# Eleven-stage transformer with FFN, GLA, MLA, conv, differential attention and PEER stages

A Trainium2 kernel in raw Bass, and a series of changes to it. Each change is traced through the code, then its result is given.

The kernel runs eleven stages in order, and each of the five engines walks the same stage list with its own instruction stream. The sync engine streams weights into four slots of `ring`. The tensor engine numbers its PSUM results as units over `psW[u % 3]`, with `unit_full` raised per filled unit and `unit_stored` per evacuated one. In a peer stage the Pool engine gathers eight rows at a time into `row_u` and `row_v`, which reuse `ring`; the vector engine takes dot products into `p_dots`, the scalar engine applies Gelu, and the tensor engine accumulates diagonal-weighted `row_v` rows into `psF`. The counters `dot_done` and `v_used`, both started at `AHEAD`, order the reuse of those rows.

## The inputs

The reference program's inputs, by name, type and shape:

~~~text
x: float32 [1, 256, 1024]
c: float32 [1, 1024]
positions: int32 [1, 256]
cond_w: float32 [2, 1024, 9216]
cond_b: float32 [2, 9216]
norm_g: float32 [2, 3, 2, 1024]
ffn_w_gu: float32 [2, 2, 1024, 5632]
ffn_w_down: float32 [2, 2, 2816, 1024]
gla_w_in: float32 [1, 1024, 3088]
gla_w_gate_up: float32 [1, 16, 512]
gla_b_gate: float32 [1, 512]
gla_g_out: float32 [1, 256]
gla_w_out: float32 [1, 1024, 1024]
kv_g_in: float32 [1024]
kv_cond_w: float32 [1024, 2048]
kv_cond_b: float32 [2048]
mla_w_kv_a: float32 [1024, 320]
mla_g_kv: float32 [256]
mla_w_kv_b: float32 [256, 2048]
mla_w_dq: float32 [1, 1024, 384]
mla_g_q: float32 [1, 384]
mla_w_uq: float32 [1, 384, 1536]
mla_w_out: float32 [1, 1024, 1024]
c_2: float32 [1, 1024]
ada_w_2: float32 [2, 2, 1024, 3072]
ada_b_2: float32 [2, 2, 3072]
ln_g_2: float32 [2, 2, 1024]
ln_b_2: float32 [2, 2, 1024]
conv_w_in_2: float32 [1, 1024, 3072]
conv_w_2: float32 [1, 3, 1024]
conv_w_out_2: float32 [1, 1024, 1024]
attn_w_qkv_2: float32 [1, 1024, 3072]
attn_lambda_2: float32 [1, 4, 64]
attn_subln_g_2: float32 [1, 128]
attn_w_o_2: float32 [1, 1024, 1024]
peer_w_q_2: float32 [2, 1024, 2048]
peer_sub_keys_2: float32 [2, 2, 128, 128]
peer_u_2: float32 [2, 16384, 1024]
peer_v_2: float32 [2, 16384, 1024]
~~~

## The kernel

This version passes the check below. Parts that the changes do not touch are left out, as marked.

~~~python
from contextlib import ExitStack
import numpy as np
import concourse.bass as bass
from concourse import mybir
F32 = mybir.dt.float32
I32 = mybir.dt.int32
U32 = mybir.dt.uint32
ALU = mybir.AluOpType
ACT = mybir.ActivationFunctionType
AX = mybir.AxisListType.X
P = 128
T = 256
TB = T // P
D = 1024
KD = D // P
HALF = 512
FF = 2816
FT = FF // P
EPS = 1e-6
LN_EPS = 1e-5
GH, GDK, GDV, GRANK, GTAU, CH = 4, 128, 256, 16, 16.0, 64
NCH = T // CH
MH, NOPE, ROPE, VH, KVL, QL = 8, 128, 64, 128, 256, 384
THETA = 10000.0
AH, ADH = 8, 64
PH, PK, NK = 8, 16, 128
NSLOT = PH * PK
ALPHA = 4.0 ** 0.25
LAMBDA_INIT = 0.8 - 0.6 * float(np.exp(-0.3))
NEG = -3.0e38
MISC = 13
RING = 4
ARENA = 14608
MRING = 2
GROUP = 8
STAGES = [("ffn", 0), ("gla", 0), ("ffn", 1), ("kv", 0), ("ffn", 2), ("mla", 0), ("ffn", 3),
          ("conv", 0), ("peer", 0), ("attn", 0), ("peer", 1)]
UNITS = {"ffn": 4 + FT, "gla": 4 + 1 + 2 + 2 + 4 + 4 + 2 + 2 + 2 + 2 + 6 + 4 + 4,
         "kv": 4 + 2 + 2 + 4 + 4, "mla": 4 + 2 + 2 + 4 + 2 + 2 + 3 * 8,
         "conv": 4 + 1 + 12, "peer": 4 + 8 + 1 + 8, "attn": 4 + 12 + 8 * 4 + 4}
LOADS = {"ffn": 11 + 6, "gla": 7 + 2, "kv": 3, "mla": 3 + 2, "conv": 6 + 2, "peer": 4, "attn": 6 + 2}
MOD_ROWS = {"kv": 2}
class Turn:
    def __init__(self):
        self.n = 0
    def next(self, k=1):
        self.n += k
        return self.n
class Stage:
    def __init__(self, n, kind, which, unit, load, mod):
        self.n, self.kind, self.which = n, kind, which
        self.u, self.w, self.m = unit, load, mod
        self.mods = 2 * MOD_ROWS.get(kind, 3)
def plan(upto):
    stages, u, w, m = [], 0, 0, 0
    for n, (kind, which) in enumerate(STAGES[:upto]):
        stages.append(Stage(n, kind, which, u, w, m))
        u += UNITS[kind]
        w += LOADS[kind]
        m += stages[-1].mods
    return stages
def build(nc, a, out, upto=len(STAGES)):
    stages = plan(upto)
    with ExitStack() as ctx:
        _program(nc, ctx, a, out, stages)
def _program(nc, ctx, a, out, stages):
    def sb(name, shape, dt=F32):
        return ctx.enter_context(nc.sbuf_tensor(name, shape, dt))
    def sem(name):
        return ctx.enter_context(nc.semaphore(name))
    ring = sb("ring", [P, RING, 4096])
    mring = sb("mring", [P, MRING, 4, HALF])
    macc = sb("macc", [P, 2, HALF])
    brow = sb("brow", [1, 2, HALF])
    M = sb("M", [P, 2, 3, D])
# ... lines 76 to 95 left out
    def view(off, *dims):
        n = int(np.prod(dims))
        assert off + n <= ARENA
        v = arena[:, off:off + n]
        if len(dims) == 2:
            return v.rearrange("p (a b) -> p a b", a=dims[0])
        if len(dims) == 3:
            return v.rearrange("p (a b c) -> p a b c", a=dims[0], b=dims[1])
        return v
# ... lines 105 to 143 left out
    p_sc = view(4096, 16, NK)
    p_oh = view(6144, NSLOT, PK)
    p_sk = view(6144, 2, P)
    p_skT = view(8192, 2, P)
# ... lines 148 to 152 left out
    p_ij = arena[:, 9472:9600].bitcast(U32)
    p_if = view(9600, NSLOT)
    p_e = view(9728, 2, NSLOT)
    p_g = view(9984, TB, NSLOT)
    p_idx = arena[:, 10240:10504].bitcast(U32)
    p_iota = small[:, 48:64]
# ... lines 159 to 161 left out
    p_w = small[:, 112:128].rearrange("p (s n) -> p s n", s=2)
    p_diag = sb("p_diag", [P, GROUP, P])
    p_junk = hT[:].rearrange("p (s a) b -> p s (a b)", s=2)
    zeros = sb("zeros", [P, P])
# ... lines 166 to 169 left out
    psF = ctx.enter_context(nc.psum_tensor("psF", [P, TB, D], F32))
    psW = [ctx.enter_context(nc.psum_tensor(f"psW{i}", [P, HALF], F32)) for i in range(3)]
    psM = ctx.enter_context(nc.psum_tensor("psM", [P, HALF], F32))
    w_loaded = [sem(f"w_loaded{i}") for i in range(RING)]
    w_used = sem("w_used")
    m_loaded = [sem(f"m_loaded{i}") for i in range(MRING)]
    m_used = sem("m_used")
    b_loaded = [sem(f"b_loaded{i}") for i in range(2)]
    g_loaded = [sem(f"g_loaded{i}") for i in range(2)]
    ln_loaded = [sem(f"ln_loaded{i}") for i in range(2)]
    misc_loaded = sem("misc_loaded")
    keys_loaded = sem("keys_loaded")
    m_reduced = sem("m_reduced")
    m_stored = sem("m_stored")
    unit_full = sem("unit_full")
    unit_stored = sem("unit_stored")
    x_ready = sem("x_ready")
    h_ready = sem("h_ready")
    root_ready = sem("root_ready")
    var_ready = sem("var_ready")
    const_ready = sem("const_ready")
    cact_ready = sem("cact_ready")
    gate_ready = sem("gate_ready")
    act_input_ready = sem("act_input_ready")
    act_result_ready = sem("act_result_ready")
    yT_ready = sem("yT_ready")
    att_ready = sem("att_ready")
    dve_step = sem("dve_step")
    act_step = sem("act_step")
    pool_step = sem("pool_step")
    state_ready = sem("state_ready")
    idx_ready = sem("idx_ready")
    u_loaded = [sem(f"u_loaded{i}") for i in range(GROUP)]
    v_loaded = [sem(f"v_loaded{i}") for i in range(GROUP)]
    dot_done = sem("dot_done")
    v_used = sem("v_used")
    AHEAD = 1
    u_free = sem("u_free")
    v_free = sem("v_free")
    w_ready = sem("w_ready")
    gelu_ready = sem("gelu_ready")
    diag_ready = sem("diag_ready")
    stored = sem("stored")
    last = stages[-1]
    def row_u(s):
        return ring[:, s // 4, (s % 4) * D:(s % 4 + 1) * D]
    def row_v(s):
        return ring[:, 2 + s // 4, (s % 4) * D:(s % 4 + 1) * D]
    def cols(w, c0, n):
        return w.rearrange("(k p) n -> p k n", p=P)[:, :, c0:c0 + n]
    def slot(i, k, n):
        return ring[:, i % RING, 0:k * n].rearrange("p (k n) -> p k n", k=k)
    def slot_kv(i, q):
        return ring[:, i % RING, 0:2048].rearrange("p (k q n) -> p k q n", k=2, q=2)[:, :, q, :]
    def stage_loads(st):
        i = st.w
        if st.kind == "ffn":
            gu = a["ffn_w_gu"][st.which // 2, st.which % 2]
            dn = a["ffn_w_down"][st.which // 2, st.which % 2].rearrange("(k p) n -> p k n", p=P)
            for s in range(11):
                yield [(slot(i, KD, HALF)[:, :, 0:256], cols(gu, 256 * s, 256)),
                       (slot(i, KD, HALF)[:, :, 256:512], cols(gu, FF + 256 * s, 256))], st.u + 5 + 2 * s
                i += 1
            for s in range(6):
                k = min(4, FT - 4 * s)
                yield [(slot(i, k, D), dn[:, 4 * s:4 * s + k, :])], None
                i += 1
        elif st.kind == "gla":
            w = a["gla_w_in"][0]
            yield [(slot(i, KD, GRANK), cols(w, 2048, GRANK))], st.u + 4
            for j, (c0, u) in enumerate(((1024, 6), (1536, 10), (2064, 12), (2576, 14), (0, 18), (512, 20))):
                yield [(slot(i + 1 + j, KD, HALF), cols(w, c0, HALF))], st.u + u
# ... lines 242 to 250 left out
        elif st.kind == "mla":
# ... lines 252 to 258 left out
            for j in range(2):
                yield [(slot(i + 3 + j, 4, D), wo[:, 4 * j:4 * j + 4, :])], None
        elif st.kind in ("conv", "attn"):
            w, wo = ((a["conv_w_in_2"][0], a["conv_w_out_2"][0]) if st.kind == "conv"
                     else (a["attn_w_qkv_2"][0], a["attn_w_o_2"][0]))
            wo = wo.rearrange("(k p) n -> p k n", p=P)
            u0 = st.u + (5 if st.kind == "conv" else 4)
            for j in range(6):
                yield [(slot(i + j, KD, HALF), cols(w, HALF * j, HALF))], u0 + 2 * j + 1
            for j in range(2):
                yield [(slot(i + 6 + j, 4, D), wo[:, 4 * j:4 * j + 4, :])], None
        else:
            for j in range(4):
                yield [(slot(i + j, KD, HALF), cols(a["peer_w_q_2"][st.which], HALF * j, HALF))], st.u + 5 + 2 * j
    loads = [l for st in stages for l in stage_loads(st)]
    assert len(loads) == last.w + LOADS[last.kind]
    landed, so_far = [], [0] * RING
    for i, l in enumerate(loads):
        so_far[i % RING] += 16 * len(l[0])
        landed.append(so_far[i % RING])
    outputs = [sum(l[1] is None for l in loads[:i + 1]) for i in range(len(loads))]
    def x_count(n):
        return TB * (1 + sum(s.kind != "kv" for s in stages[:n]))
    def h_count(n):
        return TB * sum(2 if s.kind in ("gla", "attn") else 1 for s in stages[:n])
    def peers(n):
        return sum(s.kind == "peer" for s in stages[:n])
    def slot_free(eng, i):
        if loads[i][1] is None:
            eng.wait_ge(w_used, outputs[i])
        else:
            eng.wait_ge(unit_full, loads[i][1] + 1)
    def output_done(eng, st):
        if st.kind == "peer":
            eng.wait_ge(v_used, AHEAD + TB * NSLOT * peers(st.n + 1))
        else:
            eng.wait_ge(w_used, outputs[st.w + LOADS[st.kind] - 1])
    def mod_source(st):
        n = st.n
        if st.kind == "kv":
            return a["kv_cond_w"], a["kv_cond_b"], 0
        if n < 7:
            layer, s = (0, n) if n < 3 else (1, n - 4)
            return (a["cond_w"][layer][:, 3 * D * s:3 * D * (s + 1)],
                    a["cond_b"][layer][3 * D * s:3 * D * (s + 1)], 0)
        i, m = divmod(n - 7, 2)
        return a["ada_w_2"][i, m], a["ada_b_2"][i, m], 1
    block = ctx.enter_context(nc.Block())
    @block.sync
    def _(sp):
        def fill(i):
            if i >= RING:
                slot_free(sp, i - RING)
            for d, s in loads[i][0]:
                sp.dma_start(d, s).then_inc(w_loaded[i % RING], 16)
        for st in stages:
            for j in range(LOADS[st.kind]):
                if j == 0 and st.n and stages[st.n - 1].kind == "peer":
                    sp.wait_ge(dot_done, AHEAD + peers(st.n) * TB * NSLOT)
                    sp.wait_ge(v_used, AHEAD + peers(st.n) * TB * NSLOT)
                fill(st.w + j)
        sp.wait_ge(x_ready, x_count(len(stages)))
        sp.dma_start(out.rearrange("o (b p) n -> p (o b) n", p=P), x[:]).then_inc(stored, 16)
        sp.wait_ge(stored, 16)
    def pool_peer(pool, st):
        tables = [a[name].rearrange("l e n -> (l e) n") for name in ("peer_u_2", "peer_v_2")]
        for b in range(TB):
            g0 = (st.which * TB + b) * NSLOT
            with pool.Fori(0, NSLOT // (2 * GROUP)) as it:
                for q in range(2):
                    done = it * (2 * GROUP) + (g0 + q * GROUP + AHEAD)
                    pool.wait_ge(idx_ready, it * 2 + (g0 // GROUP + q + 1 + st.which))
                    pool.wait_ge(dot_done, done)
                    pool.sem_inc(u_free, 1)
                    slot_free(pool, st.w + 3)
                    for s in range(GROUP):
                        pool.indirect_dma_start(
                            out=row_u(s), out_offset=None, in_=tables[0],
                            in_offset=bass.IndirectOffsetOnAxis(ap=p_icur[:, q, s:s + 1], axis=0),
                        ).then_inc(u_loaded[s], 16)
                    pool.wait_ge(v_used, done)
                    pool.sem_inc(v_free, 1)
                    slot_free(pool, st.w + 3)
                    for s in range(GROUP):
                        pool.indirect_dma_start(
                            out=row_v(s), out_offset=None, in_=tables[1],
                            in_offset=bass.IndirectOffsetOnAxis(ap=p_icur[:, q, s:s + 1], axis=0),
                        ).then_inc(v_loaded[s], 16)
    @block.gpsimd
    def _(pool):
        chain = Turn()
        def link(ins):
            ins.then_inc(pool_step, 1)
            pool.wait_ge(pool_step, chain.next())
        pool.dma_start(x[:], a["x"].rearrange("o (b p) n -> p (o b) n", p=P)).then_inc(misc_loaded, 16)
        for i, name in enumerate(("c", "c_2")):
            pool.dma_start(cvec[:, i, :], a[name].rearrange("o (p k) -> p (o k)", p=P)).then_inc(misc_loaded, 16)
        pool.dma_start(small[:, 8:10].bitcast(I32), a["positions"].rearrange("o (b p) -> p (o b)", p=P),
                       allow_slow_non_contiguous=True).then_inc(misc_loaded, 16)
        pool.dma_start(g_wup[0:GRANK, :], a["gla_w_gate_up"][0]).then_inc(misc_loaded, 16)
        pool.dma_start(brs, a["gla_b_gate"]).then_inc(misc_loaded, 16)
        pool.dma_start(gout[:], a["gla_g_out"].to_broadcast([P, GDV])).then_inc(misc_loaded, 16)
        pool.dma_start(lamt[:], a["attn_lambda_2"].rearrange("o a b -> o (a b)").to_broadcast([P, 4 * ADH]))\
            .then_inc(misc_loaded, 16)
        def modulation_loads(st):
            w, b, block2 = mod_source(st)
            par = st.n % 2
            if st.n >= 2:
                pool.wait_ge(x_ready, x_count(st.n - 1))
                if stages[st.n - 2].kind == "kv":
                    pool.wait_ge(h_ready, h_count(st.n - 1))
            if block2:
                i, m = divmod(st.n - 7, 2)
                for j, name in enumerate(("ln_g_2", "ln_b_2")):
                    pool.dma_start(ln[:, par, j, :], a[name][i, m:m + 1, :].to_broadcast([P, D]))\
                        .then_inc(ln_loaded[par], 16)
# ... lines 375 to 419 left out
        for st in stages:
            if st.kind == "peer":
                pool.wait_ge(x_ready, x_count(st.n))
                pool.dma_start(p_sk, a["peer_sub_keys_2"][st.which].rearrange("s n d -> n s d"))\
                    .then_inc(keys_loaded, 16)
            if st.n + 1 < len(stages):
                modulation_loads(stages[st.n + 1])
            if st.kind == "peer":
                pool_peer(pool, st)
    @block.tensor
    def _(pe):
        t_h, t_sum, t_dve = Turn(), Turn(), Turn()
        def open_unit(u):
            if u >= 3:
                pe.wait_ge(unit_stored, u - 2)
            return psW[u % 3]
        def have(u):
            pe.wait_ge(unit_stored, u + 1)
        def arrived(i):
            pe.wait_ge(w_loaded[i % RING], landed[i])
        def sum_row(n):
            if n >= 1:
                pe.wait_ge(m_stored, n)
            pe.wait_ge(m_used, 2 * n + 2)
            pe.matmul(psM[:], ones[:], macc[:, n % 2, :], start=True, stop=False)
            pe.wait_ge(b_loaded[n % 2], 16 * (n // 2 + 1))
            pe.matmul(psM[:], ones[0:1, :], brow[:, n % 2, :], start=False, stop=True).then_inc(m_reduced, 1)
        def hook(st, q, of):
            if st.n + 1 < len(stages):
                nx = stages[st.n + 1]
                for j in range(nx.mods * max(q - 1, 0) // of, nx.mods * q // of):
                    sum_row(nx.m + j)
        def transposes(u):
            for b in range(TB):
                pe.wait_ge(h_ready, t_h.next())
                for g in range(2):
                    ps = open_unit(u)
                    for j in range(4):
                        ins = pe.transpose(ps[:, j * P:(j + 1) * P], h[:, b, (4 * g + j) * P:(4 * g + j + 1) * P],
                                           ident[:])
                    ins.then_inc(unit_full, 1)
                    u += 1
            return u
        def by_weights(u, w, rhs, kd, tiles, c0=0):
            for t in range(0, tiles, 2):
                ps = open_unit(u)
                for j in range(2):
                    for k in range(kd):
                        ins = pe.matmul(ps[:, j * T:(j + 1) * T], w[:, k, c0 + (t + j) * P:c0 + (t + j + 1) * P],
                                        rhs[:, k, :], start=(k == 0), stop=(k == kd - 1))
                ins.then_inc(unit_full, 1)
                u += 1
            return u
        def by_tokens(u, w, lhs, kd, n):
            for b in range(TB):
                ps = open_unit(u)
                for k in range(kd):
                    ins = pe.matmul(ps[:, 0:n], lhs[:, k, b * P:(b + 1) * P], w[:, k, 0:n],
                                    start=(k == 0), stop=(k == kd - 1))
                ins.then_inc(unit_full, 1)
                u += 1
            return u
# ... lines 482 to 618 left out
        def mla(st):
# ... lines 620 to 648 left out
            def score(u, b, g):
                n = (b + 1) * P
                ps = open_unit(u)
                for hh in range(2):
                    hd = 2 * g + hh
                    pe.matmul(ps[:, hh * T:hh * T + n], m_qnT[:, hd, b * P:(b + 1) * P], knT[:, hd, 0:n],
                              start=True, stop=False)
                    ins = pe.matmul(ps[:, hh * T:hh * T + n], m_qrT[:, g, b * P:(b + 1) * P], krT[:, hh, 0:n],
                                    start=False, stop=True)
                ins.then_inc(unit_full, 1)
            def turn(u, s, b):
                pe.wait_ge(att_ready, t_sum.next())
                ps = open_unit(u)
                for hh in range(2):
                    for kb in range(b + 1):
                        ins = pe.transpose(ps[:, (2 * hh + kb) * P:(2 * hh + kb + 1) * P],
                                           m_p[:, s % 2, hh, kb * P:(kb + 1) * P], ident[:])
                ins.then_inc(unit_full, 1)
            def value(u, s, b, g):
                have(u - 1)
                ps = open_unit(u)
                for hh in range(2):
                    hd = 2 * g + hh
                    for kb in range(b + 1):
                        ins = pe.matmul(ps[:, hh * P:(hh + 1) * P], vmla[:, kb, hd * P:(hd + 1) * P],
                                        m_pT[:, s % 2, 2 * hh + kb, :], start=(kb == 0), stop=(kb == b))
                ins.then_inc(unit_full, 1)
# ... lines 676 to 681 left out
            project(st, i + 3, hT, KD, 3)
        def conv(st):
            u = transposes(st.u)
            i = st.w
# ... lines 686 to 694 left out
            project(st, i + 6, c_gc, KD, 6)
        def attn(st):
            u = transposes(st.u)
            i = st.w
# ... lines 699 to 737 left out
            project(st, i + 6, hT, KD, 6)
        def peer(st):
            u = transposes(st.u)
            i = st.w
# ... lines 742 to 744 left out
                u = by_weights(u, slot(i + j, KD, HALF), hT, KD, 4)
                hook(st, j, 4)
            pe.wait_ge(keys_loaded, 16 * (st.which + 1))
            ps = open_unit(u)
            for j in range(2):
                ins = pe.transpose(ps[:, j * P:(j + 1) * P], p_sk[:, j, :], ident[:])
            ins.then_inc(unit_full, 1)
            have(u)
            u += 1
            for b in range(TB):
                for g in range(4):
                    ps = open_unit(u)
                    for j in range(4):
                        ins = pe.matmul(ps[:, j * P:(j + 1) * P], p_qT[:, 4 * g + j, b * P:(b + 1) * P],
                                        p_skT[:, j % 2, :], start=True, stop=True)
                    ins.then_inc(unit_full, 1)
                    u += 1
            hook(st, 4, 4)
            for b in range(TB):
                g0 = (st.which * TB + b) * NSLOT
                for f in range(2):
                    pe.matmul(psF[:, b, f * HALF:(f + 1) * HALF], zeros[:], h[:, b, f * HALF:(f + 1) * HALF],
                              start=True, stop=False, skip_group_check=True)
                with pe.Fori(0, NSLOT // (2 * GROUP)) as it:
                    for q in range(2):
                        for s in range(GROUP):
                            pe.wait_ge(v_loaded[s], it * 32 + (g0 // GROUP + q + 1) * 16)
                            pe.wait_ge(diag_ready, it * (2 * GROUP) + (g0 + q * GROUP + s + 1))
                            for f in range(2):
                                ins = pe.matmul(psF[:, b, f * HALF:(f + 1) * HALF], p_diag[:, s, :],
                                                row_v(s)[:, f * HALF:(f + 1) * HALF],
                                                start=False, stop=(s == GROUP - 1), skip_group_check=True)
                            ins.then_inc(v_used, 1)
        pe.sem_inc(v_used, AHEAD)
        pe.wait_ge(const_ready, 1)
        for n in range(stages[0].mods):
            sum_row(n)
        table = {"ffn": ffn, "gla": gla, "kv": kv, "mla": mla, "conv": conv, "attn": attn, "peer": peer}
        for st in stages:
            table[st.kind](st)
    @block.scalar
    def _(act):
        t_step, t_in, t_var = Turn(), Turn(), Turn()
        def link(ins):
            ins.then_inc(act_step, 1)
            act.wait_ge(act_step, t_step.next())
        def full(u):
            act.wait_ge(unit_full, u + 1)
        def have(u):
            act.wait_ge(unit_stored, u + 1)
        def root_mean_square(st, src, b):
            link(act.activation(h[:, b, :], src, ACT.Square, scale=D ** -0.5, accum_out=sums[:, b:b + 1]))
            act.activation(roots[:, b:b + 1], sums[:, b:b + 1], ACT.Sqrt, bias=eps6).then_inc(root_ready, 1)
        def roots_of(src, acc, parts, width, junk):
            for j in range(parts):
                ins = act.activation(junk(j), src(j), ACT.Square, scale=width ** -0.5, accum_out=acc[:, j:j + 1])
            link(ins)
            act.activation(acc[:, 0:parts], acc[:, 0:parts], ACT.Sqrt, bias=eps6).then_inc(act_result_ready, 1)
        def ffn(st):
            u = st.u + 4
            for j in range(FT):
                full(u + j)
                if j >= 2:
                    have(u + j - 2)
                act.activation(sg[:, j % 2, :], psW[(u + j) % 3][:, 0:T], ACT.Silu).then_inc(gate_ready, 1)
        def gla(st):
            for b in range(TB):
# ... lines 812 to 829 left out
        def kv(st):
            for b in range(TB):
                have(st.u + 4 + b)
                roots_of(lambda j: kv_raw[:, b, 0:KVL], stats[:, b:b + 1], 1, KVL,
                         lambda j: h[:, b, 0:KVL])
        def mla(st):
            for b in range(TB):
                have(st.u + 4 + b)
                roots_of(lambda j: m_c[:, b, :], stats[:, b:b + 1], 1, QL,
                         lambda j: h[:, b, 0:QL])
            for s in range(8):
                n = (s // 4 + 1) * P
                act.wait_ge(act_input_ready, t_in.next())
                for hh in range(2):
                    ins = act.activation(m_p[:, s % 2, hh, 0:n], m_p[:, s % 2, hh, 0:n], ACT.Exp,
                                         bias=stats[:, 8 + 4 * (s % 2) + hh:9 + 4 * (s % 2) + hh],
                                         accum_out=stats[:, 10 + 4 * (s % 2) + hh:11 + 4 * (s % 2) + hh])
                ins.then_inc(act_result_ready, 1)
        def conv(st):
            pass
        def attn(st):
            for s in range(16):
                n = (s // 8 + 1) * P
                act.wait_ge(act_input_ready, t_in.next())
                for part in range(2):
                    p = a_p[:, s // 2 % 2, s % 2, part, 0:n]
                    c = 8 + 4 * (s % 2) + part
                    ins = act.activation(p, p, ACT.Exp, bias=stats[:, c:c + 1], accum_out=stats[:, c + 2:c + 3])
                ins.then_inc(act_result_ready, 1)
            act.wait_ge(act_input_ready, t_in.next())
            act.activation(stats[:, 0:16], stats[:, 0:16], ACT.Sqrt, scale=1.0 / (2 * ADH), bias=eps5)\
                .then_inc(act_result_ready, 1)
        def peer(st):
            for b in range(TB):
                act.wait_ge(act_input_ready, t_in.next())
                act.activation(p_if, p_if, ACT.Exp).then_inc(act_result_ready, 1)
            for b in range(TB):
                g0 = (st.which * TB + b) * NSLOT
                with act.Fori(0, NSLOT // (2 * GROUP)) as it:
                    for q in range(2):
                        act.wait_ge(dot_done, it * (2 * GROUP) + (g0 + (q + 1) * GROUP + AHEAD))
                        act.activation(p_gel[:, q, :], p_dots[:, q, :], ACT.Gelu).then_inc(gelu_ready, 1)
        act.wait_ge(misc_loaded, 16 * MISC)
        act.activation(cact[:], cvec[:], ACT.Silu).then_inc(cact_ready, 1)
        act.wait_ge(act_input_ready, t_in.next())
        act.activation(rope[:], rope[:], ACT.Sin).then_inc(act_result_ready, 1)
        act.activation(lam2, lam2, ACT.Exp).then_inc(act_result_ready, 1)
        table = {"ffn": ffn, "gla": gla, "kv": kv, "mla": mla, "conv": conv, "attn": attn, "peer": peer}
        act.wait_ge(const_ready, 1)
        for st in stages:
            if st.n < 7:
                for b in range(TB):
                    act.wait_ge(x_ready, x_count(st.n) - TB + b + 1)
                    root_mean_square(st, x[:, b, :], b)
            table[st.kind](st)
            if st.n < 7 and st.kind != "kv":
                output_done(act, st)
                for b in range(TB):
                    root_mean_square(st, psF[:, b, :], b)
            if st.n >= 7:
                for b in range(TB):
                    act.wait_ge(var_ready, t_var.next())
                    act.activation(roots[:, b:b + 1], lnag[:, b, 1:2], ACT.Sqrt, bias=eps5).then_inc(root_ready, 1)
    @block.vector
    def _(dve):
        t_step, t_act, t_root = Turn(), Turn(), Turn()
        def link(ins):
            ins.then_inc(dve_step, 1)
            dve.wait_ge(dve_step, t_step.next())
        def full(u):
            dve.wait_ge(unit_full, u + 1)
            return psW[u % 3]
        def store(u, dst, src):
            full(u)
            dve.tensor_copy(dst, src).then_inc(unit_stored, 1)
            return u + 1
        def from_act(k=1):
            dve.wait_ge(act_result_ready, t_act.next(k))
# ... lines 908 to 940 left out
        def hook(st, q, of):
            if st.n + 1 < len(stages):
                nx = stages[st.n + 1]
                new = range(nx.mods * q // of, nx.mods * min(q + 1, of) // of)
                summed = range(nx.mods * max(q - 1, 0) // of, nx.mods * q // of)
                for i in range(max(len(new), len(summed))):
                    if i < len(new):
                        accumulate(nx.m + new[i], int(nx.n >= 7))
                    if i < len(summed):
                        store_row(nx, summed[i])
        def store_turned(u):
            for b in range(TB):
                for g in range(2):
                    ps = psW[u % 3][:].rearrange("p (j t) -> p j t", j=4)
                    u = store(u, hT[:, 4 * g:4 * g + 4, b * P:(b + 1) * P], ps)
            return u
# ... lines 957 to 994 left out
        def ffn(st):
            u = store_turned(st.u)
            for j in range(FT):
                ps = full(u)
                dve.wait_ge(gate_ready, t_gate.next())
                dve.tensor_tensor(actT[:, j, :], sg[:, j % 2, :], ps[:, T:2 * T], ALU.mult).then_inc(unit_stored, 1)
                u += 1
                if j % 2:
                    hook(st, j // 2, 11)
            hook(st, 11, 11)
# ... lines 1005 to 1070 left out
        def rotate(dst, src, b, heads, tmp):
            cs = [rope[:, i, b, :].unsqueeze(1).to_broadcast([P, heads, ROPE // 2]) for i in range(2)]
            x1, x2 = src[:, :, 0:ROPE // 2], src[:, :, ROPE // 2:ROPE]
            y1, y2 = dst[:, :, 0:ROPE // 2], dst[:, :, ROPE // 2:ROPE]
            dve.tensor_tensor(y1, x1, cs[0], ALU.mult)
            dve.tensor_tensor(y2, x1, cs[1], ALU.mult)
            dve.tensor_tensor(tmp[:, 0], x2, cs[1], ALU.mult)
            link(dve.tensor_tensor(tmp[:, 1], x2, cs[0], ALU.mult))
            dve.tensor_tensor(y1, y1, tmp[:, 0], ALU.subtract)
            return dve.tensor_tensor(y2, y2, tmp[:, 1], ALU.add)
# ... lines 1081 to 1109 left out
        def mla(st):
# ... lines 1111 to 1158 left out
            hook(st, 3, 3)
        def conv(st):
            u = store_turned(st.u)
            u = store(u, c_w, psW[u % 3][:, 0:24])
# ... lines 1163 to 1185 left out
            hook(st, 6, 6)
        def attn(st):
            u = store_turned(st.u)
            dve.memset(a_k[ADH:, :, 0, :], 0.0)
# ... lines 1190 to 1246 left out
        def top16(vals, best, where, groups):
            for half in range(2):
                sl = slice(8 * half, 8 * half + 8)
                for g in range(groups):
                    ins = dve.max(best[:, g, sl], vals[:, g, :])
                link(ins)
                for g in range(groups):
                    ins = dve.max_index(where[:, g, sl], best[:, g, sl], vals[:, g, :])
                if half == 0:
                    for g in range(groups):
                        ins = dve.match_replace(vals[:, g, :], best[:, g, sl], vals[:, g, :], NEG)
                link(ins)
        def choose(st, b):
# ... lines 1260 to 1267 left out
            for s in range(2):
# ... lines 1269 to 1272 left out
                link(dve.tensor_copy(p_if, p_ij))
                link(dve.tensor_tensor(p_oh, p_if.unsqueeze(2).to_broadcast([P, NSLOT, PK]),
                                       p_iota.unsqueeze(1).to_broadcast([P, NSLOT, PK]), ALU.is_equal))
                oh = p_oh.rearrange("p (h k) i -> p h k i", h=PH)
                link(dve.tensor_tensor(oh, oh, sf[:, :, s, :].unsqueeze(2).to_broadcast([P, PH, PK, PK]), ALU.mult))
                link(dve.tensor_reduce(p_e[:, s, :], p_oh, AX, ALU.add))
            link(dve.scalar_tensor_tensor(p_e[:, 0, :], p_e[:, 0, :], float(NK), p_e[:, 1, :], ALU.mult, ALU.add))
            dve.tensor_scalar(p_idx[:, b * NSLOT:(b + 1) * NSLOT], p_e[:, 0, :], float(st.which * NK * NK), None, ALU.add)
            lg = p_if.rearrange("p (h k) -> p h k", h=PH)
            dve.tensor_tensor(lg, p_ts, p_ts[:, :, 0:1].to_broadcast([P, PH, PK]), ALU.subtract)\
                .then_inc(act_input_ready, 1)
            from_act()
            link(dve.tensor_reduce(stats[:, 0:PH], lg, AX, ALU.add))
            link(dve.reciprocal(stats[:, 0:PH], stats[:, 0:PH]))
            link(dve.tensor_tensor(p_g[:, b, :].rearrange("p (h k) -> p h k", h=PH), lg,
                                   stats[:, 0:PH].unsqueeze(2).to_broadcast([P, PH, PK]), ALU.mult))
        def peer(st):
            u = store_turned(st.u)
            for j in range(4):
                for g in range(2):
                    u = store(u, p_qT[:, 4 * j + 2 * g:4 * j + 2 * g + 2, :],
                              psW[u % 3][:].rearrange("p (a b) -> p a b", a=2))
                hook(st, j, 4)
            u = store(u, p_skT, psW[u % 3][:, 0:2 * P].rearrange("p (a b) -> p a b", a=2))
            for b in range(TB):
                for g in range(4):
                    u = store(u, p_sc[:, 4 * g:4 * g + 4, :], psW[u % 3][:].rearrange("p (a b) -> p a b", a=4))
                dve.wait_ge(unit_stored, u)
                choose(st, b)
            hook(st, 4, 4)
            dve.memset(p_idx[:, TB * NSLOT:], 0)
            dve.tensor_copy(p_icur[:, 0, :], p_idx[:, 0:GROUP]).then_inc(idx_ready, 1)
            for b in range(TB):
                g0 = (st.which * TB + b) * NSLOT
                with dve.Fori(0, NSLOT // (2 * GROUP)) as it:
                    for q in range(2):
                        group = it * 2 + (g0 // GROUP + q)
                        for s in range(GROUP):
                            dve.wait_ge(u_loaded[s], group * 16 + 16)
                            dve.wait_ge(dot_done, group * GROUP + (max(s - 1, 0) + AHEAD))
                            dve.scalar_tensor_tensor(p_junk[:, s % 2, :], row_u(s), 1.0, h[:, b, :], ALU.mult, ALU.mult,
                                                     accum_out=p_dots[:, q, s:s + 1]).then_inc(dot_done, 1)
                        dve.wait_ge(v_used, group * GROUP + AHEAD)
                        nxt = it * (2 * GROUP) + (b * NSLOT + (q + 1) * GROUP)
                        dve.tensor_copy(p_icur[:, 1 - q, :], p_idx[:, bass.ds(nxt, GROUP)]).then_inc(idx_ready, 1)
                        dve.wait_ge(gelu_ready, group + 1)
                        cur = it * (2 * GROUP) + q * GROUP
                        dve.tensor_tensor(p_w[:, q, :], p_gel[:, q, :], p_g[:, b, bass.ds(cur, GROUP)],
                                          ALU.mult).then_inc(w_ready, 1)
                        dve.wait_ge(w_ready, group + 1)
                        for s in range(GROUP):
                            dve.tensor_scalar(p_diag[:, s, :], ident[:], p_w[:, q, s:s + 1], None, ALU.mult)\
                                .then_inc(diag_ready, 1)
        t_gate = Turn()
        dve.sem_inc(dot_done, AHEAD)
        dve.wait_ge(const_ready, 1)
        dve.wait_ge(misc_loaded, 16 * MISC)
        posf, ang, kk = small[:, 10:12], view(0, TB, 32), view(64, 2, 64)
        rv = rope[:].rearrange("p s b c -> p s (b c)")
        angf = arena[:, 0:64]
        link(dve.tensor_copy(posf, small[:, 8:10].bitcast(I32)))
        for b in range(TB):
            ins = dve.tensor_scalar(ang[:, b, :], invf[:], posf[:, b:b + 1], None, ALU.mult)
        link(ins)
        magic = 1.5 * 2.0 ** 23
        for s in range(2):
            ins = dve.tensor_scalar(kk[:, s, :], angf, 1.0 / (2 * np.pi), 0.25 * (1 - s), ALU.mult, ALU.add)
        link(ins)
        link(dve.tensor_scalar(kk, kk, magic, None, ALU.add))
        link(dve.tensor_scalar(kk, kk, -magic, None, ALU.add))
        link(dve.scalar_tensor_tensor(rv, kk, -6.28125, angf.unsqueeze(1).to_broadcast([P, 2, 64]), ALU.mult, ALU.add))
        c2 = 0.00193500518798828125
        link(dve.scalar_tensor_tensor(rv, kk, -c2, rv, ALU.mult, ALU.add))
        link(dve.scalar_tensor_tensor(rv, kk, -(2 * np.pi - 6.28125 - c2), rv, ALU.mult, ALU.add))
        link(dve.tensor_scalar(rv[:, 0, :], rv[:, 0, :], np.pi / 2, None, ALU.add))
        link(dve.tensor_scalar(rv, rv, 3.1415925, -3.1415925, ALU.min, ALU.max))
        lv = lamt[:].rearrange("p (a b c) -> p a b c", a=2, b=2)
        lp = view(256, 2, ADH)
        link(dve.tensor_tensor(lp, lv[:, :, 0, :], lv[:, :, 1, :], ALU.mult))
        dve.tensor_reduce(lam2, lp, AX, ALU.add).then_inc(act_input_ready, 1)
        from_act(2)
        link(dve.tensor_tensor(neg_lam, lam2[:, 1:2], lam2[:, 0:1], ALU.subtract))
        dve.tensor_scalar(neg_lam, neg_lam, -LAMBDA_INIT, None, ALU.add).then_inc(x_ready, 1)
        dve.wait_ge(x_ready, 1)
        dve.tensor_copy(posf, posf).then_inc(x_ready, 1)
        dve.wait_ge(cact_ready, 1)
        for j in range(stages[0].mods):
            accumulate(j, 0)
            if j:
                store_row(stages[0], j - 1)
        store_row(stages[0], stages[0].mods - 1)
        table = {"ffn": ffn, "gla": gla, "kv": kv, "mla": mla, "conv": conv, "attn": attn, "peer": peer}
        for st in stages:
            prepare(st)
# ... lines 1367 to 1369 left out
_INS = ["x", "c", "positions", "cond_w", "cond_b", "norm_g", "ffn_w_gu", "ffn_w_down", "gla_w_in",
# ... lines 1371 to 1375 left out
def kernel(**inputs):
# ... lines 1377 to 1383 left out
    for name, v in given.items():
        arrays[f"in_{name}_dram"] = v
        args[name] = nc.dram_tensor(f"in_{name}_dram", v.shape, mybir.dt.from_np(v.dtype), kind="ExternalInput").ap()
    out = nc.dram_tensor("out_0_dram", (1, T, D), F32, kind="ExternalOutput").ap()
# ... lines 1388 to 1391 left out
~~~

## The check

Each version is built for the chip and then run in the instruction-level simulator with its race detector on. The run must end, and the outputs must be finite and agree with the reference within bounds. A version can fail by a data race (a PSUM bank conflict among them), a semaphore race, a deadlock, NaN or inf, wrong values, a read of memory that it has not written, or a refusal by the build. The simulator fills memory that was never written with NaN and refuses most reads of bytes that still belong to an earlier tile.

## Change 1, to the kernel above

This one passes the check and is taken as given; a later change starts from it.

~~~diff
--- before.py
+++ after.py
@@ -337,7 +337,6 @@
                             in_offset=bass.IndirectOffsetOnAxis(ap=p_icur[:, q, s:s + 1], axis=0),
                         ).then_inc(u_loaded[s], 16)
                     pool.wait_ge(v_used, done)
-                    pool.sem_inc(v_free, 1)
                     slot_free(pool, st.w + 3)
                     for s in range(GROUP):
                         pool.indirect_dma_start(
~~~

## Change 2, on top of change 1

~~~diff
--- before.py
+++ after.py
@@ -290,7 +290,7 @@
             eng.wait_ge(unit_full, loads[i][1] + 1)
     def output_done(eng, st):
         if st.kind == "peer":
-            eng.wait_ge(v_used, AHEAD + TB * NSLOT * peers(st.n + 1))
+            eng.wait_ge(v_used, TB * NSLOT * peers(st.n + 1))
         else:
             eng.wait_ge(w_used, outputs[st.w + LOADS[st.kind] - 1])
     def mod_source(st):
@@ -314,8 +314,8 @@
         for st in stages:
             for j in range(LOADS[st.kind]):
                 if j == 0 and st.n and stages[st.n - 1].kind == "peer":
-                    sp.wait_ge(dot_done, AHEAD + peers(st.n) * TB * NSLOT)
-                    sp.wait_ge(v_used, AHEAD + peers(st.n) * TB * NSLOT)
+                    sp.wait_ge(dot_done, peers(st.n) * TB * NSLOT)
+                    sp.wait_ge(v_used, peers(st.n) * TB * NSLOT)
                 fill(st.w + j)
         sp.wait_ge(x_ready, x_count(len(stages)))
         sp.dma_start(out.rearrange("o (b p) n -> p (o b) n", p=P), x[:]).then_inc(stored, 16)
@@ -326,10 +326,9 @@
             g0 = (st.which * TB + b) * NSLOT
             with pool.Fori(0, NSLOT // (2 * GROUP)) as it:
                 for q in range(2):
-                    done = it * (2 * GROUP) + (g0 + q * GROUP + AHEAD)
+                    done = it * (2 * GROUP) + (g0 + q * GROUP)
                     pool.wait_ge(idx_ready, it * 2 + (g0 // GROUP + q + 1 + st.which))
                     pool.wait_ge(dot_done, done)
-                    pool.sem_inc(u_free, 1)
                     slot_free(pool, st.w + 3)
                     for s in range(GROUP):
                         pool.indirect_dma_start(
@@ -774,7 +773,6 @@
                                                 row_v(s)[:, f * HALF:(f + 1) * HALF],
                                                 start=False, stop=(s == GROUP - 1), skip_group_check=True)
                             ins.then_inc(v_used, 1)
-        pe.sem_inc(v_used, AHEAD)
         pe.wait_ge(const_ready, 1)
         for n in range(stages[0].mods):
             sum_row(n)
@@ -866,7 +864,7 @@
                 g0 = (st.which * TB + b) * NSLOT
                 with act.Fori(0, NSLOT // (2 * GROUP)) as it:
                     for q in range(2):
-                        act.wait_ge(dot_done, it * (2 * GROUP) + (g0 + (q + 1) * GROUP + AHEAD))
+                        act.wait_ge(dot_done, it * (2 * GROUP) + (g0 + (q + 1) * GROUP))
                         act.activation(p_gel[:, q, :], p_dots[:, q, :], ACT.Gelu).then_inc(gelu_ready, 1)
         act.wait_ge(misc_loaded, 16 * MISC)
         act.activation(cact[:], cvec[:], ACT.Silu).then_inc(cact_ready, 1)
@@ -1308,10 +1306,10 @@
                         group = it * 2 + (g0 // GROUP + q)
                         for s in range(GROUP):
                             dve.wait_ge(u_loaded[s], group * 16 + 16)
-                            dve.wait_ge(dot_done, group * GROUP + (max(s - 1, 0) + AHEAD))
+                            dve.wait_ge(dot_done, group * GROUP + max(s - 1, 0))
                             dve.scalar_tensor_tensor(p_junk[:, s % 2, :], row_u(s), 1.0, h[:, b, :], ALU.mult, ALU.mult,
                                                      accum_out=p_dots[:, q, s:s + 1]).then_inc(dot_done, 1)
-                        dve.wait_ge(v_used, group * GROUP + AHEAD)
+                        dve.wait_ge(v_used, group * GROUP)
                         nxt = it * (2 * GROUP) + (b * NSLOT + (q + 1) * GROUP)
                         dve.tensor_copy(p_icur[:, 1 - q, :], p_idx[:, bass.ds(nxt, GROUP)]).then_inc(idx_ready, 1)
                         dve.wait_ge(gelu_ready, group + 1)
@@ -1323,7 +1321,6 @@
                             dve.tensor_scalar(p_diag[:, s, :], ident[:], p_w[:, q, s:s + 1], None, ALU.mult)\
                                 .then_inc(diag_ready, 1)
         t_gate = Turn()
-        dve.sem_inc(dot_done, AHEAD)
         dve.wait_ge(const_ready, 1)
         dve.wait_ge(misc_loaded, 16 * MISC)
         posf, ang, kk = small[:, 10:12], view(0, TB, 32), view(64, 2, 64)
~~~

The change takes the offset `AHEAD` out of the increments and printed waits of `dot_done` and `v_used`, and drops the increment of `u_free`. Two things are to be checked: whether every remaining wait on `dot_done` and `v_used` counts from zero as its increments do, and whether the first gathers into `row_u` and `row_v` may rightly start at a threshold of zero.

Both counters now start at 0. A peer stage adds TB * NSLOT = 256 to each: one `dot_done` per dot and one `v_used` per row's matmul pair. `output_done` and `sp` wait for 256 per peer stage. Counting groups G across peer stages, the scalar engine waits for 8(G + 1), all eight dots of the group. The vector engine's dot s waits for 8G + s - 1 from s = 1 on, so the dot two places back, the last writer of `p_junk[:, s % 2, :]`, has finished. Its `v_used` wait of 8G means that the previous group's pairs are done with `p_diag` and that their gathers have landed. Each wait counts from zero as its increments do.

For the first group `done` is 0 and passes at once. No dot or pair has used the rows yet; the slots hold projection weights. `slot_free` waits for `unit_full` of `st.u + 12`, past the eight projection units, before each set of gathers, and `idx_ready` of 1 supplies the indices. From group 1 on, 8G means that all earlier rows were consumed. The dropped `u_free` increment feeds none of these waits.

Verdict: it passes the check.

Result: the version passed the check.

## Change 3, to the kernel above

~~~diff
--- before.py
+++ after.py
@@ -775,7 +775,6 @@
                                                 row_v(s)[:, f * HALF:(f + 1) * HALF],
                                                 start=False, stop=(s == GROUP - 1), skip_group_check=True)
                             ins.then_inc(v_used, 1)
-        pe.sem_inc(v_used, AHEAD)
         pe.wait_ge(const_ready, 1)
         for n in range(stages[0].mods):
             sum_row(n)
~~~

The change removes the tensor engine's initial `pe.sem_inc(v_used, AHEAD)` and leaves every wait on `v_used` as it was. Two things are to be checked: whether the first `pool.wait_ge(v_used, done)` can be met before any matmul on `row_v` has run, and whether the `v_used` target in `output_done` equals the increments that the peer stages make.

For the first peer group `done` is 0 + `AHEAD` = 1. `dot_done` still receives its initial 1 from the vector engine, so Pool passes that wait and issues the eight gathers into `row_u`. It then meets `pool.wait_ge(v_used, done)` with `v_used` at 0. The gathers into `row_v` stand behind this line. The increments of `v_used` left are those on the row matmuls, and the first such matmul comes after `pe.wait_ge(v_loaded[s], ...)` of 16, which the first `row_v` gather would raise. Pool waits for the tensor engine and the tensor engine waits for Pool.

The vector engine joins them. Its eight dots bring `dot_done` to 9 and release Gelu, then `dve.wait_ge(v_used, group * GROUP + AHEAD)` asks for 1 and holds. The scalar engine then waits for `dot_done` of 17 and `sp` for 257.

In `output_done` the target for the first peer stage is 1 + 256 = 257, while that stage's matmul pairs add 256. That wait is unreachable too, but the circle at the first group is closed long before it.

Verdict: it deadlocks.

Result: the version deadlocked.

~~~text
DeadlockException: Deadlock detected!
simulate(): machine quiescent with 6 timeline(s) still parked — deadlock:
  Core 0: PL waits for PE, PE waits for PL.
  The program has branches, so an instruction said to be still to come may never run.
  Core 0: PL is stuck at I-783 (EventSemaphore, just before kernel.py:343): v_used (Sem153) is 0 and must be >= 1. PE I-4759 (Matmult, kernel.py:774) would add 1, but comes 2 instructions after I-10517, where PE is stuck; 63 more instructions would add to it.
  Core 0: PE is stuck at I-10517 (FusedRegOps, just before kernel.py:774): v_loaded0 (Sem144) is 0 and must be >= 16. PL I-787 (DMACopy, kernel.py:343) would add 16, but comes 2 instructions after I-783, where PL is stuck; 7 more instructions would add to it.
[cut]
~~~

## Change 4, to the kernel above

~~~diff
--- before.py
+++ after.py
@@ -1309,10 +1309,10 @@
                         group = it * 2 + (g0 // GROUP + q)
                         for s in range(GROUP):
                             dve.wait_ge(u_loaded[s], group * 16 + 16)
-                            dve.wait_ge(dot_done, group * GROUP + (max(s - 1, 0) + AHEAD))
+                            dve.wait_ge(dot_done, group * GROUP + max(s - 1, 0))
                             dve.scalar_tensor_tensor(p_junk[:, s % 2, :], row_u(s), 1.0, h[:, b, :], ALU.mult, ALU.mult,
                                                      accum_out=p_dots[:, q, s:s + 1]).then_inc(dot_done, 1)
-                        dve.wait_ge(v_used, group * GROUP + AHEAD)
+                        dve.wait_ge(v_used, group * GROUP)
                         nxt = it * (2 * GROUP) + (b * NSLOT + (q + 1) * GROUP)
                         dve.tensor_copy(p_icur[:, 1 - q, :], p_idx[:, bass.ds(nxt, GROUP)]).then_inc(idx_ready, 1)
                         dve.wait_ge(gelu_ready, group + 1)
~~~

The change drops `AHEAD` from the vector engine's two waits, on `dot_done` and `v_used`, in the loop of `peer`, and keeps the initial increments. Two things are to be checked: whether the `dot_done` wait still covers the previous write of `p_junk[:, s % 2, :]`, and whether the `v_used` wait still covers the previous group's last use of `p_icur` and `p_diag`.

`dve.sem_inc(dot_done, AHEAD)` still sets `dot_done` to 1 before any dot. In the first group the dots at s = 0 and 1 wait for 0, and the dot at s = 2 waits for `max(s - 1, 0)` = 1. The initial 1 alone meets that. The dots at s = 0 and s = 2 both write `p_junk[:, 0, :]`, a view of `hT`, so the wait meant to show the dot at s = 0 finished shows nothing. Program order does not replace it: the Trainium skill (VectorE: DVE Perf Modes) says that the drain between vector instructions is not a data-visibility fence. The two writes of `hT` are unordered.

`v_used` also starts at 1. In group 1 the wait is for 8, reached after seven row pairs. The eighth pair may still be reading `p_diag[:, 7, :]` when the vector engine rewrites it. That is a second fault and a hazard for values on a chip, but it needs group 1. The `p_junk` pair is met in group 0, at its third dot.

Verdict: it fails with a data race.

Result: the version failed with a data race.

~~~text
RaceCondition: Single-core race (core 0)
WRITE(hT) without proper synchronization with prior op WRITE(hT) which is DVE instruction #1282, but this WRITE is only synchronized with DVE instructions through #1281.
Prior Instruction I-8987 : DVE TensorScalarPtr wait:S[dot_done]>=R[DVE_tmp_8984] out=[dt.float32@hT_set:[[2048, 128], [1, 1024]], dt.float32@small_set+64:[[320, 128], [1, 1]]] in=[dt.float32@ring_set:[[16384, 128], [1, 1024]], 1, dt.float32@h_set:[[2048, 128], [1, 1024]]] op0=AluOpType.mult reverse0=False op1=AluOpType.mult reverse1=False apply_transpose=False is_tensor_scalar_addr=False is_scalar_tensor_tensor=True is_tensor_tensor_scan=False negate_second_output=False  update:S[dot_done]++1
[cut]
~~~

## Change 5, on top of change 2

~~~diff
--- before.py
+++ after.py
@@ -203,9 +203,6 @@
     v_loaded = [sem(f"v_loaded{i}") for i in range(GROUP)]
     dot_done = sem("dot_done")
     v_used = sem("v_used")
-    AHEAD = 1
-    u_free = sem("u_free")
-    v_free = sem("v_free")
     w_ready = sem("w_ready")
     gelu_ready = sem("gelu_ready")
     diag_ready = sem("diag_ready")
@@ -321,6 +318,7 @@
         sp.dma_start(out.rearrange("o (b p) n -> p (o b) n", p=P), x[:]).then_inc(stored, 16)
         sp.wait_ge(stored, 16)
     def pool_peer(pool, st):
+        slot_free(pool, st.w + 3)
         tables = [a[name].rearrange("l e n -> (l e) n") for name in ("peer_u_2", "peer_v_2")]
         for b in range(TB):
             g0 = (st.which * TB + b) * NSLOT
@@ -329,14 +327,12 @@
                     done = it * (2 * GROUP) + (g0 + q * GROUP)
                     pool.wait_ge(idx_ready, it * 2 + (g0 // GROUP + q + 1 + st.which))
                     pool.wait_ge(dot_done, done)
-                    slot_free(pool, st.w + 3)
                     for s in range(GROUP):
                         pool.indirect_dma_start(
                             out=row_u(s), out_offset=None, in_=tables[0],
                             in_offset=bass.IndirectOffsetOnAxis(ap=p_icur[:, q, s:s + 1], axis=0),
                         ).then_inc(u_loaded[s], 16)
                     pool.wait_ge(v_used, done)
-                    slot_free(pool, st.w + 3)
                     for s in range(GROUP):
                         pool.indirect_dma_start(
                             out=row_v(s), out_offset=None, in_=tables[1],
~~~

The change deletes `AHEAD`, `u_free` and `v_free`, and calls `slot_free` once at the top of `pool_peer` in place of before each set of gathers. Two things are to be checked: whether that single `slot_free` orders every gather into `row_u` and `row_v` after the projection's reads of `ring`, and whether no remaining line names `AHEAD`, `u_free` or `v_free`.

The peer stage's four loads are read by units `st.u + 4` to `st.u + 11`, two per load. `slot_free(pool, st.w + 3)` looks up `st.u + 11` and waits for `unit_full` of `st.u + 12`, after the last of those reads. `unit_full` is only added to and Pool runs its stream in order, so every gather into `row_u` and `row_v` follows that one wait. Between its new place and its old ones stand only loop control and waits before the first gather, so no work that the projection needs is held back: `keys_loaded` and `modulation_loads` are issued before `pool_peer`. Reuse between groups rests on `done` = 8G, counting groups G across peer stages: `dot_done` and `v_used` start at 0, so 8G means that all earlier rows were read.

As for the names, `done`, both `sp` waits, `output_done`, the scalar wait and the vector waits are plain multiples and offsets of `GROUP` and `NSLOT` in the version it starts from. Its printed increments of `dot_done` and `v_used` are those on the dots and the matmuls. The deleted `AHEAD`, `u_free` and `v_free` appear in none of these expressions.

Verdict: it passes the check.

Result: the version passed the check.
